# A change to a kernel

A Trainium2 kernel in Tile. Each change is traced through the code before it is run; then its result is given, and at the end why.

## The inputs

From the reference program:

~~~python
D_MODEL = 1024
BATCH = 1
SEQ = 512
DEPTH = 1
MOBA_HEADS = 8
MOBA_HEAD_DIM = 64
MOBA_BLOCK = 256
MOBA_TOPK = 3
MOBA_QCHUNK = 64
SWA_Q_HEADS = 8
SWA_KV_HEADS = 2
SWA_HEAD_DIM = 64
SWA_WINDOW = 128
SWA_BLOCK = 128
MEM_HEADS = 4
MEM_HEAD_DIM = 128
MEM_LEN = 256
NUM_BUCKETS = 32
MAX_EXACT = NUM_BUCKETS // 2
REL_MAX_DISTANCE = 128
N_SELF_HEADS = MOBA_HEADS + SWA_Q_HEADS
FFN_HIDDEN = 2816
CONV_WIDTH = 3
RMS_EPS = 1e-6
MOBA_W = MOBA_HEADS * MOBA_HEAD_DIM
SWA_QW = SWA_Q_HEADS * SWA_HEAD_DIM
SWA_KVW = SWA_KV_HEADS * SWA_HEAD_DIM
MEM_W = MEM_HEADS * MEM_HEAD_DIM
IN_SPLITS = (MOBA_W, MOBA_W, MOBA_W, SWA_QW, SWA_KVW, SWA_KVW, MEM_W, D_MODEL, D_MODEL, D_MODEL)
IN_WIDTH = 3 * MOBA_W + SWA_QW + 2 * SWA_KVW + MEM_W + 3 * D_MODEL
kernel_name = "hybrid_moba_swa_mem_convffn"
_drawn_inputs = setup_inputs
def setup_inputs(seed: int = 0) -> dict:
    key = jax.random.key(seed)
    ks = jax.random.split(key, 20)
    L, D, F = DEPTH, D_MODEL, FFN_HIDDEN
    return {
        "x": _normal(ks[0], (BATCH, SEQ, D), 1.0),
        "mem": _normal(ks[1], (BATCH, MEM_LEN, D), 1.0),
        "norm_mix_pre": 1.0 + _normal(ks[2], (L, D), 0.05),
        "norm_mix_post": 1.0 + _normal(ks[3], (L, D), 0.05),
        "norm_ffn_pre": 1.0 + _normal(ks[4], (L, D), 0.05),
        "norm_ffn_post": 1.0 + _normal(ks[5], (L, D), 0.05),
        "norm_mem": 1.0 + _normal(ks[6], (L, D), 0.05),
        "w_in": _normal(ks[7], (L, D, IN_WIDTH), D ** -0.5),
        "rel_bias": _normal(ks[8], (NUM_BUCKETS, N_SELF_HEADS), 0.3),
        "swa_sinks": _normal(ks[9], (L, SWA_Q_HEADS), 1.0),
        "w_mem_kv": _normal(ks[10], (L, D, 2 * MEM_W), D ** -0.5),
        "w_branch_moba": _normal(ks[11], (L, MOBA_W, D), MOBA_W ** -0.5),
        "w_branch_swa": _normal(ks[12], (L, SWA_QW, D), SWA_QW ** -0.5),
        "w_branch_mem": _normal(ks[13], (L, MEM_W, D), MEM_W ** -0.5),
        "w_out": _normal(ks[14], (L, D, D), D ** -0.5),
        "w_ffn_up": _normal(ks[15], (L, D, 2 * F), D ** -0.5),
        "ffn_conv_w": _normal(ks[16], (L, CONV_WIDTH, 2 * F), CONV_WIDTH ** -0.5),
        "ffn_conv_b": _normal(ks[17], (L, 2 * F), 0.02),
        "w_ffn_down": _normal(ks[18], (L, F, D), F ** -0.5),
    }
def setup_inputs(seed=0):
    import zlib
    import numpy as np
    out = dict(_drawn_inputs(seed))
    spreads = {}
    factors = {'ffn_conv_b': 3.461}
    for name, (base, spread) in spreads.items():
        noise = np.random.default_rng([zlib.crc32(name.encode()), seed]).standard_normal(out[name].shape)
        drawn = base * np.exp(spread * noise) if base else spread * noise
        out[name] = __import__('jax').numpy.asarray(drawn.astype(out[name].dtype))
    for name, factor in factors.items():
        out[name] = (out[name] * factor).astype(out[name].dtype)
    return out
~~~

## The kernel

This version passes the check below.

~~~python
import math
from contextlib import ExitStack
import numpy as np
import concourse.bass as bass
import concourse.tile as tile
from concourse import mybir
from concourse.masks import make_identity
from concourse._compat import with_exitstack
F32 = mybir.dt.float32
F32R = mybir.dt.float32r
AF = mybir.ActivationFunctionType
ALU = mybir.AluOpType
AX = mybir.AxisListType
PSUM = bass.MemoryType.PSUM
DRAM = bass.MemoryType.DRAM
P = 128
SEQ = 512
D = 1024
KD = D // P
TT = SEQ // P
MEM_LEN = 256
FH = 2816
NF = FH // P
EPS = 1e-6
BIG = 1e30
VLEN = 640
EARLY = 4
NG = 5
NS = 4 * NG
C_QMB, C_KMB, C_VMB, C_QSW, C_KSW, C_QME = 0, 512, 1024, 1536, 2048, 2304
C_GMB, C_GSW, C_GME = 2816, 3840, 4864
@with_exitstack
def tile_hybrid_layer(
    ctx: ExitStack,
    tc: tile.TileContext,
    x, mem, norm_mix_pre, norm_mix_post, norm_ffn_pre, norm_ffn_post, norm_mem,
    w_in, rel_bias, swa_sinks, w_mem_kv, w_branch_moba, w_branch_swa, w_branch_mem,
    w_out, w_ffn_up, ffn_conv_w, ffn_conv_b, w_ffn_down,
    onehot, maskrow, out,
):
    nc = tc.nc
    act, dve, pool, pe, sp = nc.scalar, nc.vector, nc.gpsimd, nc.tensor, nc.sync
    x2, mem2, out2 = x[0], mem[0], out[0]
    win, wkv = w_in[0], w_mem_kv[0]
    cp = ctx.enter_context(tc.tile_pool(name="cp", bufs=1))
    wp = ctx.enter_context(tc.tile_pool(name="wp", bufs=3))
    mp = ctx.enter_context(tc.tile_pool(name="mp", bufs=2))
    pp = ctx.enter_context(tc.tile_pool(name="pp", bufs=2, space=PSUM))
    dr = ctx.enter_context(tc.tile_pool(name="dr", bufs=1, space=DRAM))
    ctx.enter_context(tc.manual_schedule(engines={mybir.EngineType.PE}))
    ap_stack = ExitStack()
    ap = ap_stack.enter_context(tc.tile_pool(name="ap", bufs=2))
    count = [0]
    def T(pool_, shape, dt, tag, bufs=None):
        count[0] += 1
        kw = {} if bufs is None else {"bufs": bufs}
        return pool_.tile(shape, dt, tag=tag, name=f"{tag}_{count[0]}", **kw)
    def PT(tag):
        return T(pp, [P, 512], F32, tag, {"pj": 2, "s": 3, "t": 2, "o": 1}[tag])
    def ring():
        return T(ap, [P, 512], F32R, "r", 23)
    def oring():
        return T(ap, [P, 512], F32R, "oT", 16)
    def tiny(n):
        return T(cp, [P, n], F32, f"tiny{n}", 12)
    def split(hi, lo, src, scale=None, eng=dve):
        if scale is None:
            act.activation(hi, src, AF.Copy)
            eng.tensor_tensor(lo, src, hi.bitcast(F32), op=ALU.subtract)
        else:
            act.activation(hi, src, AF.Copy, scale=scale)
            dve.scalar_tensor_tensor(lo, src, scale, hi.bitcast(F32), op0=ALU.mult, op1=ALU.subtract)
    stream = []
    units = {}
    issued = [0]
    on_pool = set()
    def issue(upto):
        while issued[0] <= min(upto, len(stream) - 1):
            i = issued[0]
            src, into = stream[i]
            k, c = src.shape[0] // P, src.shape[1]
            raw = T(wp, [P, 1024], F32, "raw", 4)
            view = raw[:].rearrange("p (k c) -> p k c", k=k)
            sp.dma_start(view, src.rearrange("(k p) c -> p k c", p=P))
            if into is None:
                dst = [(T(wp, [P, 1024], F32R, "whi", 3)[:], T(wp, [P, 1024], F32R, "wlo", 3)[:])]
            else:
                dst = into()
            hi, lo = [], []
            n = max(1, k // len(dst))
            for j, (a, b) in enumerate(dst):
                a3, b3 = (w.rearrange("p (k c) -> p k c", k=n) for w in (a, b))
                part = view[:, j * n : (j + 1) * n, :] if k > 1 else view[:, :, j * c // len(dst) : (j + 1) * c // len(dst)]
                split(a3, b3, part, eng=pool if i in on_pool else dve)
                hi += [a3[:, q, :] for q in range(n)]
                lo += [b3[:, q, :] for q in range(n)]
            units[i] = (hi, lo)
            issued[0] += 1
    def block(src, into=None):
        stream.append((src, into))
        return len(stream) - 1
    def unit(i, ahead=2):
        issue(i + ahead)
        return units[i]
    def mm3(ps, wh, wl, xh, xl, start, stop):
        pe.matmul(ps, wh, xh, start=start, stop=False)
        pe.matmul(ps, wh, xl, start=False, stop=False)
        pe.matmul(ps, wl, xh, start=False, stop=stop)
    def product(idx, c0, act_h, act_l, kc, evac, n=SEQ, every=2, ahead=2):
        u = unit(idx, ahead)
        ps = PT("pj")
        for k in range(kc):
            mm3(ps[:, 0:n], u[0][k][:, c0 : c0 + P], u[1][k][:, c0 : c0 + P], act_h(k), act_l(k), k == 0, k == kc - 1)
            if (k + 1) % every == 0:
                if k == kc - 1:
                    evac(ps)
                yield
    class Filler:
        def __init__(self):
            self.tasks = []
            self.at = 0
            self.gen = None
        def add(self, name, *args, **kw):
            self.tasks.append((name, lambda: product(*args, **kw)))
        def add_gen(self, name, make):
            self.tasks.append((name, make))
        def step(self, n):
            for _ in range(n):
                for p_ in pending:
                    p_[0] += 1
                while self.at < len(self.tasks):
                    if self.gen is None:
                        self.gen = self.tasks[self.at][1]()
                    try:
                        next(self.gen)
                        break
                    except StopIteration:
                        self.gen = None
                        self.at += 1
        def until(self, name):
            last = max(i for i, t in enumerate(self.tasks) if t[0] == name)
            while self.at <= last:
                self.step(1)
    fill = Filler()
    pending = []
    def later(f):
        pending.append([0, f])
    def flush(age=2):
        while pending and pending[0][0] >= age:
            pending.pop(0)[1]()
    col = lambda c: block(win[:, c : c + P])
    def merge_blocks(gcol, wb, c2):
        return [col(gcol + (2 * c2 + j) * P) for j in range(2)] + [block(wb[:, c2 * 256 : c2 * 256 + 256])]
    def moba_blocks(pr):
        return [col(c + pr * P) for c in (C_KMB, C_QMB, C_VMB)]
    b_mem = [block(wkv[:, c * P : (c + 1) * P]) for c in range(4)]
    b_mem += [block(wkv[k * 256 : (k + 1) * 256, 512:1024]) for k in range(4)]
    b_qme = [col(C_QME + h * P) for h in range(4)]
    b_ksw, b_vsw = col(C_KSW), col(C_KSW + P)
    b_qsw = [col(C_QSW + pr * P) for pr in range(4)]
    b_gme = [merge_blocks(C_GME, w_branch_mem[0], c2) for c2 in range(4)]
    b_mb = [moba_blocks(0)]
    b_gsw = []
    for pr in range(1, 4):
        b_mb.append(moba_blocks(pr))
        b_gsw.append(merge_blocks(C_GSW, w_branch_swa[0], pr - 1))
    b_gsw.append(merge_blocks(C_GSW, w_branch_swa[0], 3))
    b_gmb = [merge_blocks(C_GMB, w_branch_moba[0], c2) for c2 in range(4)]
    b_up = [None] * (2 * NF)
    def up_block(i, into=None):
        c = i // 2 + NF * (i % 2)
        b_up[i] = block(w_ffn_up[0][:, c * P : (c + 1) * P], into)
    b_out = []
    out_home = {3: ring, 4: oring, 5: oring, 6: oring, 7: oring}
    for k in range(KD):
        home = out_home.get(k)
        b_out.append(block(w_out[0][k * P : (k + 1) * P, :], home and (lambda home=home: [(home()[:], home()[:]) for _ in range(2)])))
    up_block(0, lambda: [tuple(T(mp, [P, 1280], F32R, "P", 2)[:, 0:1024] for _ in range(2))])
    up_block(1, lambda: [tuple(T(ap, [P, 512], F32R, "pt", 5)[:] for _ in range(2)) for _ in range(2)])
    for i in range(2, 2 * NF):
        up_block(i)
    on_pool.update(b_mem[:3] + b_up[:3])
    issue(0)
    mem_t = []
    for t in range(2):
        mem_t.append([T(mp, [P, 512], F32, "mx", 8)[:] for _ in range(2)])
        for h in range(2):
            sp.dma_start(mem_t[t][h], mem2[t * P : (t + 1) * P, h * 512 : (h + 1) * 512])
    gains = T(mp, [P, 512], F32, "gt", 2)
    for j, g in enumerate((norm_mem, norm_mix_pre, norm_ffn_pre)):
        act.dma_start(gains[8 * j : 8 * j + 8, 0:P], g[0].rearrange("(k p) -> k p", p=P))
    ident = T(cp, [P, P], F32, "ident")
    make_identity(nc, ident)
    mhalf = T(cp, [P, 4], F32, "mhalf")
    pool.memset(mhalf[:], -0.5)
    def root(ss, r=None):
        v, r = tiny(1), tiny(1) if r is None else r
        dve.scalar_tensor_tensor(v[:], ss[:, 0:1], EPS, ss[:, 1:2], op0=ALU.add, op1=ALU.add)
        pool.tensor_tensor(r[:], v[:], mhalf[:, 0:1], op=ALU.pow)
        return r
    def rstd(halves, r=None):
        ss = tiny(2)
        junk = [T(mp, [P, 512], F32, "o", 3) for _ in range(2)]
        act.activation(junk[0][:], halves[0], AF.Square, scale=1.0 / math.sqrt(D), accum_out=ss[:, 0:1])
        dve.scalar_tensor_tensor(junk[1][:], halves[1], 1.0 / D, halves[1], op0=ALU.mult, op1=ALU.mult, accum_out=ss[:, 1:2])
        return root(ss, r)
    def norm_rows(halves):
        r = rstd(halves)
        dve.tensor_scalar(halves[0], halves[0], r[:], None, op0=ALU.mult)
        act.activation(halves[1], halves[1], AF.Copy, scale=r[:])
    def transposed(rows, k, tag, hi, lo, gcol):
        ps = PT(tag)
        n = len(rows) * P
        for t, halves in enumerate(rows):
            pe.transpose(ps[:, t * P : (t + 1) * P], halves[k // 4][:, (k % 4) * P : (k % 4 + 1) * P], ident[:])
        split(hi, lo, ps[:, 0:n], gam[:, gcol + k : gcol + k + 1])
    psg = PT("t")
    pe.transpose(psg[:, 0:24], gains[0:24, 0:P], ident[0:24, 0:24])
    gam = T(cp, [P, 24], F32, "gam")
    dve.tensor_copy(gam[:], psg[:, 0:24])
    crow = ffn_conv_w.rearrange("l t (c p) -> (l t c) p", p=P)
    brow = ffn_conv_b.rearrange("l (c p) -> (l c) p", p=P)
    memT = [oring() for _ in range(KD)]
    mem_h = lambda k: memT[k][:, 0:MEM_LEN]
    mem_l = lambda k: memT[k][:, MEM_LEN:SEQ]
    k_me, v_me = {}, []
    mem_sc = [T(cp, [P, 1], F32, f"mem_sc{t}") for t in range(2)]
    mem_r = T(mp, [P, 512], F32, "gt", 2)
    ones = mem_r[:, MEM_LEN : MEM_LEN + P]
    pool.memset(ones, 1.0)
    def mem_rows():
        ps = PT("o")
        for t in range(2):
            diag = T(mp, [P, 512], F32, "op", 2)
            dve.tensor_scalar(diag[:, 0:P], ident[:], rstd(mem_t[t], mem_sc[t])[:], None, op0=ALU.mult)
            pe.matmul(ps[:, t * P : (t + 1) * P], ones, diag[:, 0:P], start=True, stop=True)
        dve.tensor_copy(mem_r[:, 0:MEM_LEN], ps[:, 0:MEM_LEN])
    def scaled(ps):
        vs = T(mp, [P, 512], F32, "o", 3)
        dve.tensor_tensor(vs[:, 0:MEM_LEN], ps[:, 0:MEM_LEN], mem_r[:, 0:MEM_LEN], op=ALU.mult)
        return vs
    def keep_k_me(h):
        def f(ps):
            vs = scaled(ps)
            kt = ring()
            split(kt[:, 0:MEM_LEN], kt[:, MEM_LEN:SEQ], vs[:, 0:MEM_LEN])
            k_me[h] = kt
        return f
    def values_mem():
        banks = [PT("t") for _ in range(2)]
        for k in range(KD):
            u = unit(b_mem[4 + k // 2], 2)
            for t in range(2):
                xh, xl = mem_h(k)[:, t * P : (t + 1) * P], mem_l(k)[:, t * P : (t + 1) * P]
                pe.matmul(banks[t][:], xh, u[0][k % 2], start=k == 0, stop=False)
                pe.matmul(banks[t][:], xh, u[1][k % 2], start=False, stop=False)
                pe.matmul(banks[t][:], xl, u[0][k % 2], start=False, stop=k == KD - 1)
            if k == KD - 1:
                for t in range(2):
                    vh, vl = ring(), ring()
                    split(vh[:], vl[:], banks[t][:], mem_sc[t][:])
                    v_me.append((vh, vl))
            yield
    mem_turn = lambda k: transposed(mem_t, k, "ststs"[k % 5], mem_h(k), mem_l(k), 0)
    for h in range(4):
        fill.add(f"kme{h}", b_mem[h], 0, mem_h, mem_l, KD, keep_k_me(h), n=MEM_LEN, every=2 if h else 1, ahead=2 if h else 0)
    for k in range(5):
        mem_turn(k)
    for k in range(5, KD):
        fill.step(1)
        mem_turn(k)
    mem_rows()
    fill.until("kme0")
    issue(3)
    x_t = []
    for t in range(TT):
        if t < 2:
            x_t.append([T(mp, [P, 512], F32, "mx", 8)[:] for _ in range(2)])
        else:
            xt = T(mp, [P, 1280], F32, "P", 2)
            x_t.append([xt[:, 0:512], xt[:, 512:1024]])
        for h in range(2):
            sp.dma_start(x_t[t][h], x2[t * P : (t + 1) * P, h * 512 : (h + 1) * 512])
    fill.add_gen("vme", values_mem)
    for t in range(TT):
        fill.until(f"kme{max(0, t - 1)}")
        norm_rows(x_t[t])
    fill.until("kme3")
    hTh = T(mp, [P, KD, SEQ], F32R, "hT", 2)
    hTl = T(mp, [P, KD, SEQ], F32R, "hT", 2)
    ra, rb_ = T(mp, [P, 512], F32, "op", 2), T(mp, [P, 512], F32, "gt", 2)
    sp.dma_start(ra[:, 0:P], crow[0:P, :])
    sp.dma_start(rb_[0:4, 0:P], crow[P:132, :])
    sp.dma_start(rb_[4:48, 0:P], brow)
    for h in range(4):
        fill.step(1)
        transposed(x_t, 2 * h, "s", hTh[:, 2 * h, :], hTl[:, 2 * h, :], 8)
        fill.step(1)
        transposed(x_t, 2 * h + 1, "s", hTh[:, 2 * h + 1, :], hTl[:, 2 * h + 1, :], 8)
    psc = PT("o")
    pe.transpose(psc[:, 0:P], ra[:, 0:P], ident[:])
    pe.transpose(psc[:, P:176], rb_[0:48, 0:P], ident[0:48, 0:48])
    convw = T(cp, [P, 176], F32, "convw")
    dve.tensor_copy(convw[:], psc[:, 0:176])
    h_h = lambda k: hTh[:, k, :]
    h_l = lambda k: hTl[:, k, :]
    oh = T(mp, [P, 1280], F32, "P", 2)
    sp.dma_start(oh[:, 0:VLEN], onehot)
    rb = T(mp, [P, 512], F32, "o", 3)
    pool.memset(rb[:, 0:P], 0.0)
    sp.dma_start(rb[0:32, 0:16], rel_bias)
    mrow = T(mp, [P, 1280], F32, "P", 2)
    sp.dma_start(mrow[0:16, 0:VLEN], maskrow)
    sink = T(cp, [P, 8], F32, "sink")
    nsink = T(cp, [P, 8], F32, "nsink")
    sp.dma_start(sink[:], bass.AP(tensor=swa_sinks.tensor, offset=swa_sinks.offset, ap=[[0, P], [1, 8]]))
    bvec = dr.tile([16, VLEN], F32, name="bvec")
    def bias_rows():
        for c0, c1 in ((0, 512), (512, VLEN)):
            ps = PT("t")
            pe.matmul(ps[:, 0 : c1 - c0], rb[:, 0:P], oh[:, c0:c1], start=True, stop=True)
            dve.scalar_tensor_tensor(mrow[0:16, c0:c1], ps[0:16, 0 : c1 - c0], -1.0, mrow[0:16, c0:c1], op0=ALU.mult, op1=ALU.add)
        sp.dma_start(bvec[:], mrow[0:16, 0:VLEN])
    bias_tiles = {}
    def bias_tile(head):
        n = 512 if head < 8 else 256
        tb = T(ap, [P, 512], F32, "tb", 2)
        sp.dma_start(tb[:, 0:n], bass.AP(tensor=bvec.tensor, offset=bvec.offset + head * VLEN, ap=[[1, P], [1, n]]))
        bias_tiles[head] = tb
    got = {}
    def q_pair(name):
        def f(ps):
            qa, qb = ring(), ring()
            for q, s, o in ((qa, 0, 64), (qb, 64, 0)):
                act.activation(q[s : s + 64], ps[s : s + 64], AF.Copy, scale=-0.125)
                dve.scalar_tensor_tensor(q[o : o + 64], ps[s : s + 64], -0.125, q[s : s + 64].bitcast(F32), op0=ALU.mult, op1=ALU.subtract)
            got[name] = (qa, qb)
        return f
    def k_pair(name):
        def f(ps):
            res = []
            pr_ = ps[:, ::-1]
            for s, o in ((0, 64), (64, 0)):
                kh, kl = ring(), ring()
                act.activation(kh[s : s + 64], pr_[s : s + 64], AF.Copy)
                dve.tensor_tensor(kl[s : s + 64], pr_[s : s + 64], kh[s : s + 64].bitcast(F32), op=ALU.subtract)
                act.activation(kh[o : o + 64], kh[s : s + 64].bitcast(F32), AF.Copy)
                dve.tensor_copy(kl[o : o + 64], kl[s : s + 64].bitcast(F32))
                res.append((kh, kl))
            got[name] = res
        return f
    def v_pair(name):
        def f(ps):
            vs = T(mp, [P, 512], F32, "o", 3)
            act.activation(vs[:], ps[:, ::-1], AF.Copy)
            def turn():
                pt = PT("s")
                for b in range(TT):
                    pe.transpose(pt[:, b * P : (b + 1) * P], vs[:, b * P : (b + 1) * P], ident[:])
                p3 = pt[:].rearrange("p (b c) -> p b c", b=TT)
                res = []
                for j in range(2):
                    v3 = ring()[:].rearrange("p (b c) -> p b c", b=TT)
                    split(v3[:, :, 0:64], v3[:, :, 64:128], p3[:, :, j * 64 : (j + 1) * 64])
                    res.append(v3)
                got[name] = res
            later(turn)
        return f
    def normalize(pt_, offs, sums):
        rc = tiny(4)
        dve.reciprocal(rc[:], sums[:])
        for i, (o, n) in enumerate(offs):
            dve.tensor_scalar(pt_[:, o : o + n], pt_[:, o : o + n], rc[:, i : i + 1], None, op0=ALU.mult)
    def transpose_out(blocks):
        n = len(blocks) * P
        ps = PT("t")
        for i, b in enumerate(blocks):
            pe.transpose(ps[:, i * P : (i + 1) * P], b, ident[:])
        hi = T(ap, [P, 512], F32R, "pt", 5)
        lo = T(ap, [P, 512], F32R, "pt", 5)
        split(hi[:, 0:n], lo[:, 0:n], ps[:, 0:n])
        return hi, lo
    def pv(po, v3, b, o0, pair, m0, n, first=False, last=False):
        pe.matmul(po[:, o0 : o0 + n], v3[:, 3 - b, :], pair[0][:, m0 : m0 + n], start=first, stop=False, skip_group_check=True)
        pe.matmul(po[:, o0 : o0 + n], v3[:, 3 - b, :], pair[1][:, m0 : m0 + n], start=False, stop=last, skip_group_check=True)
    def o_half(po, opair, s):
        tmp = T(mp, [P, 512], F32, "o", 3)
        act.activation(tmp[0:64], po[64:128], AF.Copy)
        dve.tensor_tensor(opair[s : s + 64], po[0:64], tmp[0:64], op=ALU.add)
    def o_split(src):
        oh_, ol_ = oring(), oring()
        split(oh_[:], ol_[:], src)
        return oh_, ol_
    def self_scores(q, kk, i, k0, n, tb, dst, limit, mn, sm):
        ps = PT("s")
        for j in range(2):
            pe.matmul(ps[:, 0:n], q[:, i * P : (i + 1) * P], kk[j][:, k0 : k0 + n], start=j == 0, stop=j == 1)
        dve.tensor_tensor_reduce(dst, ps[:, 0:n], tb[:, 0:n], 1.0, limit, ALU.add, ALU.min, mn[:, i : i + 1])
        act.activation(dst, dst, AF.Exp, bias=mn[:, i : i + 1], scale=-1.0, accum_out=sm[:, i : i + 1])
    def moba_head(head, q, kk, v3, opair, s0):
        offs = [(0, 128), (128, 256), (384, 384), (768, 512)]
        p_ = T(mp, [P, 1280], F32, "P", 2)
        mn, sm = tiny(4), tiny(4)
        blk = lambda i, b: p_[:, offs[i][0] + (i - b) * P : offs[i][0] + (i - b + 1) * P]
        def score(i):
            o, n = offs[i]
            self_scores(q, kk, i, 512 - n, n, bias_tiles[head], p_[:, o : o + n], 3e38, mn, sm)
        for i in (3, 2, 1):
            score(i)
        yield
        score(0)
        normalize(p_, offs, sm)
        yield
        t0 = transpose_out([blk(i, 0) for i in range(4)])
        t1 = transpose_out([blk(1, 1), blk(2, 1), blk(3, 1), blk(3, 3)])
        yield
        po = PT("o")
        pv(po, v3, 0, 0, t0, 0, 512, first=True)
        t2 = transpose_out([blk(2, 2), blk(3, 2)])
        pv(po, v3, 1, 128, t1, 0, 384)
        pv(po, v3, 3, 384, t1, 384, 128)
        yield
        pv(po, v3, 2, 256, t2, 0, 256, last=True)
        o_half(po, opair, s0)
        yield
    def swa_head(head, q, kk, v3, opair, s0):
        offs = [(0, 128), (128, 256), (384, 256), (640, 256)]
        p_ = T(mp, [P, 1280], F32, "P", 2)
        mn, sm, es = tiny(4), tiny(4), tiny(4)
        blk = lambda i, b: p_[:, offs[i][0] + (i - b) * P : offs[i][0] + (i - b + 1) * P]
        def score(i):
            o, n = offs[i]
            self_scores(q, kk, i, (3 - i) * P, n, bias_tiles[8 + head], p_[:, o : o + n], nsink[:, head : head + 1], mn, sm)
        for i in (3, 2, 1):
            score(i)
        yield
        score(0)
        act.activation(es[:], mn[:], AF.Exp, bias=sink[:, head : head + 1])
        dve.tensor_tensor(sm[:], sm[:], es[:], op=ALU.add)
        normalize(p_, offs, sm)
        yield
        t0 = transpose_out([blk(0, 0), blk(1, 0), blk(2, 2), blk(3, 2)])
        t1 = transpose_out([blk(1, 1), blk(2, 1), blk(3, 3)])
        yield
        po = PT("o")
        pv(po, v3, 0, 0, t0, 0, 256, first=True)
        pv(po, v3, 2, 256, t0, 256, 256)
        pv(po, v3, 1, 128, t1, 0, 256)
        pv(po, v3, 3, 384, t1, 256, 128, last=True)
        o_half(po, opair, s0)
        yield
    def mem_head(h, q, kt, out_):
        qh, ql = q
        p_ = T(mp, [P, 1280], F32, "P", 2)
        mn, sm = tiny(4), tiny(4)
        for g in range(2):
            ps = PT("s")
            for j in range(2):
                isl = slice((2 * g + j) * P, (2 * g + j + 1) * P)
                dst = ps[:, j * 256 : (j + 1) * 256]
                pe.matmul(dst, qh[:, isl], kt[:, 0:256], start=True, stop=False)
                pe.matmul(dst, qh[:, isl], kt[:, 256:512], start=False, stop=False)
                pe.matmul(dst, ql[:, isl], kt[:, 0:256], start=False, stop=True)
            dve.tensor_reduce(mn[:, 2 * g : 2 * g + 2], ps[:].rearrange("p (a b) -> p a b", a=2), axis=AX.X, op=ALU.min)
            for j in range(2):
                i = 2 * g + j
                act.activation(p_[:, i * 256 : (i + 1) * 256], ps[:, j * 256 : (j + 1) * 256], AF.Exp, bias=mn[:, i : i + 1], scale=-1.0, accum_out=sm[:, i : i + 1])
            yield
        normalize(p_, [(i * 256, 256) for i in range(4)], sm)
        pts = [transpose_out([p_[:, i * 256 + b * P : i * 256 + (b + 1) * P] for i in range(4)]) for b in range(2)]
        yield
        po = PT("o")
        for b in range(2):
            mm3(po[:], v_me[b][0][:, h * P : (h + 1) * P], v_me[b][1][:, h * P : (h + 1) * P], pts[b][0][:], pts[b][1][:], b == 0, b == 1)
        out_.append(o_split(po[:]))
        yield
    def drive(gen, steps):
        for n in steps:
            next(gen)
            fill.step(n)
            flush()
        assert next(gen, None) is None
    merged, mT, gates = [], [], {}
    def add_merge(branch, c2, blocks, oT):
        def gate(j):
            def f(ps):
                g = T(mp, [P, 512], F32, "gt", 2)
                act.activation(g[:], ps[:], AF.Tanh, scale=0.5)
                gates[j] = g
            return f
        def mix(j):
            def f(ps):
                g, c = gates[j], 2 * c2 + j
                if branch == 0:
                    m = T(mp, [P, 512], F32, "mx", 8)
                    merged.append(m)
                    dve.scalar_tensor_tensor(m[:], g[:], 1.0, ps[:], op0=ALU.add, op1=ALU.mult)
                else:
                    dve.scalar_tensor_tensor(g[:], g[:], 1.0, ps[:], op0=ALU.add, op1=ALU.mult)
                    pool.tensor_tensor(merged[c][:], merged[c][:], g[:], op=ALU.add)
                if branch == 2:
                    mh, ml = ring(), ring()
                    split(mh[:], ml[:], merged[c][:], 0.5)
                    mT.append((mh, ml))
            return f
        for j in range(2):
            fill.add(f"gate{branch}_{2 * c2 + j}", blocks[j], 0, h_h, h_l, KD, gate(j))
        for j in range(2):
            fill.add(f"mix{branch}_{2 * c2 + j}", blocks[2], j * P, lambda k: oT[k][0][:], lambda k: oT[k][1][:], 4, mix(j))
    o_me, o_sw, o_mb = [], [], []
    def q_mem(h):
        def f(ps):
            qh, ql = ring(), ring()
            split(qh[:], ql[:], ps[:], -1.0 / math.sqrt(128.0))
            got[f"qme{h}"] = (qh, ql)
        return f
    add = lambda name, idx, evac: fill.add(name, idx, 0, h_h, h_l, KD, evac)
    for h in range(4):
        add(f"qme{h}", b_qme[h], q_mem(h))
    add("ksw", b_ksw, k_pair("ksw"))
    add("vsw", b_vsw, v_pair("vsw"))
    for pr in range(4):
        add(f"qsw{pr}", b_qsw[pr], q_pair(f"qsw{pr}"))
    fill.until("qme0")
    flush(0)
    fill.until("qme1")
    bias_rows()
    for h in range(4):
        fill.until(f"qme{h}")
        drive(mem_head(h, got[f"qme{h}"], k_me[h], o_me), (2, 3, 2, 1))
    bias_tile(8)
    dve.tensor_scalar(nsink[:], sink[:], -1.0, None, op0=ALU.mult)
    for c2 in range(4):
        add_merge(0, c2, b_gme[c2], o_me)
    def add_moba(pr):
        for nm, idx, kind in zip("kqv", b_mb[pr], (k_pair, q_pair, v_pair)):
            add(f"{nm}mb{pr}", idx, kind(f"{nm}mb{pr}"))
    add_moba(0)
    for pr in range(4):
        fill.until(f"qsw{pr}")
        flush(0)
        opair = T(mp, [P, 512], F32, "op", 2)
        for j in range(2):
            h = 2 * pr + j
            bias_tile(8 + h + 1 if h < 7 else 0)
            drive(swa_head(h, got[f"qsw{pr}"][j], got["ksw"][h // 4], got["vsw"][h // 4], opair, 64 * j), (2, 3, 2, 0))
        o_sw.append(o_split(opair[:]))
    for pr in range(1, 4):
        add_moba(pr)
        add_merge(1, pr - 1, b_gsw[pr - 1], o_sw)
    add_merge(1, 3, b_gsw[3], o_sw)
    for c2 in range(4):
        add_merge(2, c2, b_gmb[c2], o_mb)
    for pr in range(4):
        fill.until(f"vmb{pr}")
        if len(pending):
            fill.step(2)
            flush(0)
            fill.step(1)
        opair = T(mp, [P, 512], F32, "op", 2)
        for j in range(2):
            h = 2 * pr + j
            if h < 7:
                bias_tile(h + 1)
            drive(moba_head(h, got[f"qmb{pr}"][j], got[f"kmb{pr}"][j], got[f"vmb{pr}"][j], opair, 64 * j), (2, 3, 2, 1, 0))
        o_mb.append(o_split(opair[:]))
    fill.until("mix2_7")
    gpost = [T(ap, [P, 512], F32, "tb", 2) for _ in range(2)]
    for h in range(2):
        sp.dma_start(gpost[h][:], bass.AP(tensor=norm_mix_post.tensor, offset=norm_mix_post.offset + h * 512, ap=[[0, P], [1, 512]]))
    x1 = {}
    h1l = T(mp, [P, KD, SEQ], F32R, "hT", 2)
    h1h = T(mp, [P, KD, SEQ], F32R, "hT", 2)
    def residual(t):
        x1[t] = [T(mp, [P, 512], F32, "mx", 8) for _ in range(2)]
        for h in range(2):
            sp.dma_start(x1[t][h][:], x2[t * P : (t + 1) * P, h * 512 : (h + 1) * 512])
    def post_norm(banks, gain):
        ss = tiny(2)
        ys = []
        for h in range(2):
            junk = T(mp, [P, 512], F32, "o", 3)
            act.activation(junk[:], banks[h], AF.Square, scale=1.0 / math.sqrt(D), accum_out=ss[:, h : h + 1])
            if h:
                r = root(ss)
            y = T(mp, [P, 512], F32, "gt" if h else "op", 2)
            dve.tensor_tensor(y[:], banks[h], gain[h][:], op=ALU.mult)
            ys.append(y)
        return r, ys
    def mix_norm(t, banks):
        r, ys = post_norm([b[:] for b in banks], gpost)
        for h in range(2):
            dve.scalar_tensor_tensor(x1[t][h][:], ys[h][:], r[:], x1[t][h][:], op0=ALU.mult, op1=ALU.add)
        r2 = rstd([a[:] for a in x1[t]])
        for h in range(2):
            dve.tensor_scalar(ys[h][:], x1[t][h][:], r2[:], None, op0=ALU.mult)
        return [y[:] for y in ys]
    def h1_turn(half, rows, k, tag):
        c = slice(half * 256, half * 256 + 256)
        transposed(rows, k, tag, h1h[:, k, c], h1l[:, k, c], 16)
    def out_block(banks, k, t):
        hs, ls = units[b_out[k]]
        a = slice(t * P, (t + 1) * P)
        mh, ml = mT[k]
        for h in range(2):
            wh, wl = (w[h] if len(w) == 2 else w[0][:, h * 512 : (h + 1) * 512] for w in (hs, ls))
            st, end = k == 0, k == KD - 1
            pe.matmul(banks[h][:], mh[:, a], wh, start=st, stop=False)
            pe.matmul(banks[h][:], mh[:, a], wl, start=False, stop=False)
            pe.matmul(banks[h][:], ml[:, a], wh, start=False, stop=end)
    rows = [[], []]
    banks = [[PT(tg) for tg in tags] for tags in ("ss", "tt")]
    for k in range(KD):
        issue(b_out[k] + 2)
        out_block(banks[0], k, 0)
        if k < KD - 2:
            out_block(banks[1], k, 1)
        if 2 <= k < 2 + TT:
            residual(k - 2)
    rows[0].append(mix_norm(0, banks[0]))
    for k in range(KD - 2, KD):
        out_block(banks[1], k, 1)
    rows[0].append(mix_norm(1, banks[1]))
    last = [[PT("pj"), PT("pj")], [PT(tg) for tg in "so"]]
    for t in range(2, TT):
        for k in range(KD):
            out_block(last[t - 2], k, t)
            if t == TT - 1:
                h1_turn(0, rows[0], k, "t")
        rows[1].append(mix_norm(t, last[t - 2]))
    turn1 = lambda k: h1_turn(1, rows[1], k, "totstoto"[k])
    early = {}
    for i in range(EARLY):
        ps = PT("s" if i < 2 else "pj")
        u = units[b_up[i]] if i < 2 else unit(b_up[i], 1)
        for k in range(KD):
            mm3(ps[:, 0:256], u[0][k], u[1][k], h1h[:, k, 0:256], h1l[:, k, 0:256], k == 0, k == KD - 1)
            if i == EARLY - 1 and k >= KD - 3:
                turn1(k - (KD - 3))
        early[i] = (ps, u)
    turn1(3)
    ap_stack.close()
    fp = ctx.enter_context(tc.tile_pool(name="fp", bufs=2))
    c_tile = lambda: T(fp, [P, 512], F32, "c", 4)
    c_next = [c_tile()]
    gpair = [T(fp, [P, 4, 2, 256], F32, "G", NG) for _ in range(NG)]
    gsum = [T(fp, [P, 3, 512], F32, "S", NG - 1)[:] for _ in range(NG - 1)]
    grest = T(fp, [P, NF - NS, SEQ], F32, "gN", 1)
    def quarters(d):
        return [[gpair[d][:, 2 * c + r].rearrange("p j c -> p (j c)") for r in range(2)] for c in range(2)]
    def sums(d):
        (a11, a12), (a21, a22) = quarters(d)
        s1, s2, s4 = (gsum[d][:, i, :] for i in range(3))
        pool.tensor_tensor(s1, a21, a22, op=ALU.subtract)
        pool.tensor_tensor(s2, s1, a11, op=ALU.subtract)
        pool.tensor_tensor(a21, a11, a21, op=ALU.subtract)
        pool.tensor_tensor(s4, a12, s2, op=ALU.add)
    def up_products(i):
        if i in early:
            ps, u = early[i]
            a = 256
        else:
            u = unit(b_up[i])
            ps = PT("t" if i < EARLY + 2 else "pj")
            a = 0
        for k in range(KD):
            mm3(ps[:, a:512], u[0][k], u[1][k], h1h[:, k, a:512], h1l[:, k, a:512], k == 0, k == KD - 1)
            yield ps
    def conv(i, ps):
        ch = i // 2 + NF * (i % 2)
        c = c_next.pop() if c_next else c_tile()
        act.activation(c[:], ps[:], AF.Identity, scale=convw[:, 88 + ch : 89 + ch], bias=convw[:, 132 + ch : 133 + ch])
        dve.scalar_tensor_tensor(c[:, 1:512], ps[:, 0:511], convw[:, 44 + ch : 45 + ch], c[:, 1:512], op0=ALU.mult, op1=ALU.add)
        dve.scalar_tensor_tensor(c[:, 2:512], ps[:, 0:510], convw[:, ch : ch + 1], c[:, 2:512], op0=ALU.mult, op1=ALU.add)
        return c
    for f in range(NF):
        if f == 0:
            for k, banks in enumerate(zip(up_products(0), up_products(1))):
                if k + 4 < KD:
                    turn1(k + 4)
            issue(b_up[EARLY + 1])
        else:
            banks = [list(up_products(2 * f))[-1]]
        cg = conv(2 * f, banks[0])
        act.activation(cg[:], cg[:], AF.Gelu_apprx_tanh)
        if f:
            banks.append(list(up_products(2 * f + 1))[-1])
            issue(b_up[min(2 * f + 3, 2 * NF - 1)])
        cv = conv(2 * f + 1, banks[1])
        if f < NS:
            halves2 = lambda ap: ap.rearrange("p (c n) -> p c n", c=2)
            pool.tensor_tensor(gpair[f // 4][:, f % 2 :: 2, f % 4 // 2, :], halves2(cg[:]), halves2(cv[:]), op=ALU.mult)
        else:
            pool.tensor_tensor(grest[:, f - NS, :], cg[:], cv[:], op=ALU.mult)
        if f < NS - 4 and f % 4 == 3:
            sums(f // 4)
    gffn = [T(fp, [P, 512], F32, "gffn", 2) for _ in range(2)]
    for h in range(2):
        sp.dma_start(gffn[h][:], bass.AP(tensor=norm_ffn_post.tensor, offset=norm_ffn_post.offset + h * 512, ap=[[0, P], [1, 512]]))
    wd = w_ffn_down[0]
    bank = {t: [PT(tg) for tg in tags] for t, tags in ((0, "st"), (1, "st"), (2, ("s", "pj")), (3, ("o", "pj")))}
    big = [T(mp, [P, KD * SEQ], F32, "hT", 2) for _ in range(2)]
    part = [b[:, q * 1024 : (q + 1) * 1024] for b in big for q in range(4)]
    raw2, last_chain = part[0:5], part[5]
    gsum.append(big[1][:, 2048 : 2048 + 1536].rearrange("p (a c) -> p a c", c=512))
    sums(NG - 1)
    keep = [T(mp, [P, 1280], F32, "P", 2) for _ in range(2)]
    s_ = [t[:, 0:512] for t in keep]
    z5 = [t[:, 512:1024] for t in keep]
    u2 = [c_tile()[:] for _ in range(2)]
    chain = {}
    def quarter(d, r, c):
        return wd[d * 512 : (d + 1) * 512, c * 512 : (c + 1) * 512].rearrange("(j r p) c -> r p j c", j=2, r=2)[r]
    two = lambda ap: ap.rearrange("p (j c) -> p j c", j=2)
    def add_in(tile_, d, r, c):
        pool.dma_start(two(tile_), quarter(d, r, c), accum_op=ALU.add)
    seq = [(n, d) for n in (1, 5, 6, 3, 7, 4) for d in range(NG)]
    seq += [(0, k) for k in range(NS, NF)] + [(2, d) for d in range(NG)]
    def fetch_down(i):
        n, d = seq[i]
        if n == 1:
            chain[d] = T(wp, [P, 1024], F32, "raw", 4)[:] if d < 4 else last_chain
            sp.dma_start(two(chain[d]), quarter(d, 0, 0))
        elif n == 3:
            act.dma_start(two(raw2[d]), quarter(d, 1, 1))
        elif n == 2:
            sp.dma_start(two(chain[d]), quarter(d, 1, 0))
        elif n == 0:
            sp.dma_start(raw2[d - NS], wd[d * P : (d + 1) * P, :])
    ready = {}
    fetched = [0]
    def prepare(i):
        while fetched[0] <= min(i + 3, len(seq) - 1):
            fetch_down(fetched[0])
            fetched[0] += 1
        n, d = seq[i]
        if n == 0:
            q = d - NS
            w = raw2[q]
            both = [T(fp, [P, 1536], F32R, "S", NG - 1) for _ in range(2)]
            wh, wl = (b[:, 0:1024] for b in both)
            xh, xl = (b[:, 1024:1536] for b in both)
            x = grest[:, q, :]
        else:
            w = raw2[d] if n in (3, 7) else chain[d]
            wh, wl = T(wp, [P, 1024], F32R, "whi", 3)[:], T(wp, [P, 1024], F32R, "wlo", 3)[:]
            xh, xl = T(fp, [P, 512], F32R, "xh", 3)[:], T(fp, [P, 512], F32R, "xl", 3)[:]
            (a11, a12), (a21, a22) = quarters(d)
            s1, s2, s4 = (gsum[d][:, q, :] for q in range(3))
            x = {1: a11, 2: a12, 3: s4, 4: a22, 5: s1, 6: s2, 7: a21}[n]
        split(wh, wl, w)
        split(xh, xl, x)
        if n in (1, 5):
            add_in(chain[d], d, *{1: (0, 1), 5: (1, 1)}[n])
        elif n == 3:
            add_in(raw2[d], d, 0, 1)
        elif n == 7:
            add_in(chain[d], d, 1, 0)
        ready[i] = (wh, wl, xh, xl)
    prepared = [0]
    def upto(i):
        while prepared[0] <= min(i, len(seq) - 1):
            prepare(prepared[0])
            prepared[0] += 1
    def down3(ps, xh, xl, wh, wl, st, end):
        pe.matmul(ps[:], xh, wh, start=st, stop=False, skip_group_check=True)
        pe.matmul(ps[:], xh, wl, start=False, stop=False, skip_group_check=True)
        pe.matmul(ps[:], xl, wh, start=False, stop=end, skip_group_check=True)
    def rest(t, h, end=True):
        c, a = slice(h * 512, (h + 1) * 512), slice(t * P, (t + 1) * P)
        for i in range(NG * 6, NG * 6 + NF - NS):
            wh, wl, xh, xl = ready[i]
            k = seq[i][1]
            down3(bank[t][h], xh[:, a], xl[:, a], wh[:, c], wl[:, c], k == NS and t > 1 and h == 1, end and k == NF - 1)
    sq = {t: tiny(2) for t in range(TT)}
    scaled_y = {}
    def finish(t, h, src):
        junk = T(mp, [P, 512], F32, "o", 3)
        act.activation(junk[:], src, AF.Square, scale=1.0 / math.sqrt(D), accum_out=sq[t][:, h : h + 1])
        y = T(mp, [P, 512], F32, "gt" if h else "op", 2)
        dve.tensor_tensor(y[:], src, gffn[h][:], op=ALU.mult)
        scaled_y[t, h] = y
    def put(t):
        r = root(sq[t])
        for h in range(2):
            y = scaled_y[t, h]
            dve.scalar_tensor_tensor(y[:], y[:], r[:], x1[t][h][:], op0=ALU.mult, op1=ALU.add)
            (sp if h else act).dma_start(out2[t * P : (t + 1) * P, h * 512 : (h + 1) * 512], y[:])
    into = {1: (0, 0), 2: (0, 0), 5: (0, 1), 3: (0, 1), 6: (2, 0), 7: (2, 0), 4: (2, 0)}
    for i, (n, d) in enumerate(seq):
        upto(i + 2)
        if n == 0:
            if d == NF - 1:
                for t in (2, 3):
                    for h in range(2):
                        rest(t, h)
                        part_ = z5[t - 2] if h else s_[t - 2]
                        dve.tensor_tensor(part_, part_, bank[t][h][:], op=ALU.add)
                        finish(t, h, part_)
                    put(t)
                for t in (0, 1):
                    rest(t, 1)
                    dve.tensor_tensor(u2[t], bank[t][1][:], u2[t], op=ALU.subtract)
                    finish(t, 1, u2[t])
            continue
        wh, wl, xh, xl = ready.pop(i)
        t0, h = into[n]
        last = n == 2 and d == NG - 1
        for j, p in ((0, 0), (1, 0), (0, 1), (1, 1)) if last else ((0, 0), (0, 1), (1, 0), (1, 1)):
            if last and p > j:
                rest(0, 0)
                finish(0, 0, bank[0][0][:])
                put(0)
            a, c = slice(j * 256 + p * P, j * 256 + (p + 1) * P), slice(j * 512, (j + 1) * 512)
            mid = n in (1, 5, 6, 7) and d == NG - 1 and j == 1
            down3(bank[t0 + p][h], xh[:, a], xl[:, a], wh[:, c], wl[:, c], n in (1, 5, 6) and d == 0 and j == 0, mid)
        if d == NG - 1:
            for p in range(2):
                if n == 1:
                    act.activation(s_[p], bank[p][0][:], AF.Copy)
                elif n == 5:
                    dve.tensor_tensor(z5[p], bank[p][1][:], s_[p], op=ALU.subtract)
                elif n == 6:
                    dve.tensor_tensor(u2[p], bank[2 + p][0][:], s_[p], op=ALU.add)
                elif n == 7:
                    dve.tensor_tensor(z5[p], z5[p], bank[2 + p][0][:], op=ALU.subtract)
    rest(1, 0)
    finish(1, 0, bank[1][0][:])
    put(1)
_INS = ["x", "mem", "norm_mix_pre", "norm_mix_post", "norm_ffn_pre", "norm_ffn_post", "norm_mem",
        "w_in", "rel_bias", "swa_sinks", "w_mem_kv", "w_branch_moba", "w_branch_swa", "w_branch_mem",
        "w_out", "w_ffn_up", "ffn_conv_w", "ffn_conv_b", "w_ffn_down"]
_OUTS = [((1, 512, 1024), "float32")]
def _shape_constants():
    c = np.arange(VLEN)
    dist = c - 127
    n = np.maximum(dist, 0)
    nf = np.maximum(n, 1).astype(np.float32)
    large = 16 + (np.log(nf / np.float32(16)) / np.float32(math.log(8.0)) * np.float32(16)).astype(np.int32)
    bucket = np.where(n < 16, n, np.minimum(large, 31))
    onehot = np.zeros((P, VLEN), np.float32)
    onehot[bucket, c] = 1.0
    mask = np.zeros((16, VLEN), np.float32)
    mask[:, dist < 0] = BIG
    mask[8:, dist >= 128] = BIG
    return {"onehot": onehot, "maskrow": mask}
def kernel(**inputs):
    import concourse.bacc as _bacc
    from concourse.bass_utils import run_bass_kernel_spmd as _run
    nc = _bacc.Bacc("TRN2", target_bir_lowering=False, num_devices=1)
    arrays, args = {}, []
    given = {n: np.ascontiguousarray(inputs[n]) for n in _INS}
    given.update(_shape_constants())
    for name, a in given.items():
        arrays[f"in_{name}_dram"] = a
        args.append(nc.dram_tensor(f"in_{name}_dram", a.shape, mybir.dt.from_np(a.dtype), kind="ExternalInput").ap())
    for i, (shape, dtype) in enumerate(_OUTS):
        args.append(nc.dram_tensor(f"out_{i}_dram", shape, mybir.dt.from_np(np.dtype(dtype)), kind="ExternalOutput").ap())
    with tile.TileContext(nc, schedule_with_timeline_sim=True) as tc:
        tile_hybrid_layer(tc, *args)
    r = _run(nc, [arrays], core_ids=[0])
    return r.results[0]["out_0_dram"]
~~~

## The check

Each version is built for the chip and then run in the instruction-level simulator with its race detector on. The run must end, and the outputs must be finite and agree with the reference within bounds. A version can fail by a data race, a semaphore race, a deadlock, NaN or inf, wrong values, a read of memory that it has not written, or a refusal by the build. The simulator fills memory that was never written with NaN and refuses most reads of bytes that still belong to an earlier tile. Tile gives a tile its slot at its first write; tiles of one tag take their slots in the order in which the code first writes them, while other ready work may be reordered; a deadlock over slots is found when the kernel is built.

## Change 1, to the kernel above

~~~diff
--- before.py
+++ after.py
@@ -74,14 +74,20 @@
     units = {}
     issued = [0]
     on_pool = set()
+    raws = {}
+    def fetch(i):
+        src = stream[i][0]
+        k = src.shape[0] // P
+        raws[i] = T(wp, [P, 1024], F32, "raw", 4)
+        sp.dma_start(raws[i][:].rearrange("p (k c) -> p k c", k=k), src.rearrange("(k p) c -> p k c", p=P))
     def issue(upto):
         while issued[0] <= min(upto, len(stream) - 1):
             i = issued[0]
             src, into = stream[i]
             k, c = src.shape[0] // P, src.shape[1]
-            raw = T(wp, [P, 1024], F32, "raw", 4)
-            view = raw[:].rearrange("p (k c) -> p k c", k=k)
-            sp.dma_start(view, src.rearrange("(k p) c -> p k c", p=P))
+            if i not in raws:
+                fetch(i)
+            view = raws.pop(i)[:].rearrange("p (k c) -> p k c", k=k)
             if into is None:
                 dst = [(T(wp, [P, 1024], F32R, "whi", 3)[:], T(wp, [P, 1024], F32R, "wlo", 3)[:])]
             else:
@@ -153,8 +159,7 @@
         return [col(gcol + (2 * c2 + j) * P) for j in range(2)] + [block(wb[:, c2 * 256 : c2 * 256 + 256])]
     def moba_blocks(pr):
         return [col(c + pr * P) for c in (C_KMB, C_QMB, C_VMB)]
-    b_mem = [block(wkv[:, c * P : (c + 1) * P]) for c in range(4)]
-    b_mem += [block(wkv[k * 256 : (k + 1) * 256, 512:1024]) for k in range(4)]
+    b_mem = [block(wkv[k * 256 : (k + 1) * 256, c : c + 512]) for c in (0, 512) for k in range(4)]
     b_qme = [col(C_QME + h * P) for h in range(4)]
     b_ksw, b_vsw = col(C_KSW), col(C_KSW + P)
     b_qsw = [col(C_QSW + pr * P) for pr in range(4)]
@@ -179,18 +184,36 @@
     up_block(1, lambda: [tuple(T(ap, [P, 512], F32R, "pt", 5)[:] for _ in range(2)) for _ in range(2)])
     for i in range(2, 2 * NF):
         up_block(i)
-    on_pool.update(b_mem[:3] + b_up[:3])
-    issue(0)
-    mem_t = []
-    for t in range(2):
-        mem_t.append([T(mp, [P, 512], F32, "mx", 8)[:] for _ in range(2)])
-        for h in range(2):
-            sp.dma_start(mem_t[t][h], mem2[t * P : (t + 1) * P, h * 512 : (h + 1) * 512])
-    gains = T(mp, [P, 512], F32, "gt", 2)
-    for j, g in enumerate((norm_mem, norm_mix_pre, norm_ffn_pre)):
-        act.dma_start(gains[8 * j : 8 * j + 8, 0:P], g[0].rearrange("(k p) -> k p", p=P))
+    on_pool.update([b_mem[3], b_mem[4]] + b_up[:3])
     ident = T(cp, [P, P], F32, "ident")
     make_identity(nc, ident)
+    opening = ExitStack()
+    opening.enter_context(tc.manual_schedule(engines={mybir.EngineType.DVE, mybir.EngineType.Activation}))
+    mem_t = [[T(mp, [P, 512], F32, "mx", 8)[:] for _ in range(2)] for _ in range(2)]
+    gains = T(mp, [P, 512], F32, "gt", 2)
+    first = [T(wp, [P, 1024], dt, tag, n) for dt, tag, n in ((F32, "raw", 4), (F32R, "whi", 3), (F32R, "wlo", 3))]
+    halves = [slice(0, 512), slice(512, 1024)]
+    def mem_rows_in(eng, t, h):
+        eng.dma_start(mem_t[t][h], mem2[t * P : (t + 1) * P, halves[h]])
+    sp_first = lambda k: wkv[k * P : (k + 1) * P, 0:512]
+    act.dma_start(gains[0:8, 0:P], norm_mem[0].rearrange("(k p) -> k p", p=P))
+    for t in range(2):
+        mem_rows_in(sp, t, 0)
+    for k in range(2):
+        sp.dma_start(first[0][:, halves[k]], sp_first(k))
+    for t in range(2):
+        mem_rows_in(sp, t, 1)
+    for i in range(1, 4):
+        fetch(i)
+    for j, g in enumerate((norm_mix_pre, norm_ffn_pre)):
+        sp.dma_start(gains[32 + 8 * j : 40 + 8 * j, 0:P], g[0].rearrange("(k p) -> k p", p=P))
+    issued[0] = 1
+    units[0] = tuple([w[:, c] for c in halves] for w in first[1:])
+    warm = PT("s")
+    def keep_warm(n):
+        for _ in range(n):
+            pe.transpose(warm[:, 0:P], ident[:], ident[:])
+    keep_warm(19)
     mhalf = T(cp, [P, 4], F32, "mhalf")
     pool.memset(mhalf[:], -0.5)
     def root(ss, r=None):
@@ -215,9 +238,9 @@
             pe.transpose(ps[:, t * P : (t + 1) * P], halves[k // 4][:, (k % 4) * P : (k % 4 + 1) * P], ident[:])
         split(hi, lo, ps[:, 0:n], gam[:, gcol + k : gcol + k + 1])
     psg = PT("t")
-    pe.transpose(psg[:, 0:24], gains[0:24, 0:P], ident[0:24, 0:24])
+    pe.transpose(psg[:, 0:8], gains[0:8, 0:P], ident[0:8, 0:8])
     gam = T(cp, [P, 24], F32, "gam")
-    dve.tensor_copy(gam[:], psg[:, 0:24])
+    dve.tensor_copy(gam[:, 0:8], psg[:, 0:8])
     crow = ffn_conv_w.rearrange("l t (c p) -> (l t c) p", p=P)
     brow = ffn_conv_b.rearrange("l (c p) -> (l c) p", p=P)
     memT = [oring() for _ in range(KD)]
@@ -228,12 +251,15 @@
     mem_r = T(mp, [P, 512], F32, "gt", 2)
     ones = mem_r[:, MEM_LEN : MEM_LEN + P]
     pool.memset(ones, 1.0)
+    diags = []
+    def mem_row_scale(t):
+        diag = T(mp, [P, 512], F32, "op", 2)
+        dve.tensor_scalar(diag[:, 0:P], ident[:], rstd(mem_t[t], mem_sc[t])[:], None, op0=ALU.mult)
+        diags.append(diag)
     def mem_rows():
         ps = PT("o")
         for t in range(2):
-            diag = T(mp, [P, 512], F32, "op", 2)
-            dve.tensor_scalar(diag[:, 0:P], ident[:], rstd(mem_t[t], mem_sc[t])[:], None, op0=ALU.mult)
-            pe.matmul(ps[:, t * P : (t + 1) * P], ones, diag[:, 0:P], start=True, stop=True)
+            pe.matmul(ps[:, t * P : (t + 1) * P], ones, diags[t][:, 0:P], start=True, stop=True)
         dve.tensor_copy(mem_r[:, 0:MEM_LEN], ps[:, 0:MEM_LEN])
     def scaled(ps):
         vs = T(mp, [P, 512], F32, "o", 3)
@@ -261,17 +287,20 @@
                     split(vh[:], vl[:], banks[t][:], mem_sc[t][:])
                     v_me.append((vh, vl))
             yield
-    mem_turn = lambda k: transposed(mem_t, k, "ststs"[k % 5], mem_h(k), mem_l(k), 0)
-    for h in range(4):
-        fill.add(f"kme{h}", b_mem[h], 0, mem_h, mem_l, KD, keep_k_me(h), n=MEM_LEN, every=2 if h else 1, ahead=2 if h else 0)
-    for k in range(5):
+    mem_turn = lambda k: transposed(mem_t, k, "tto"[k % 3], mem_h(k), mem_l(k), 0)
+    kbank = [PT(tg) for tg in ("s", "s", "pj", "pj")]
+    def keys_mem(k):
+        u = units[b_mem[k // 2]]
+        for h in range(4):
+            c = slice(h * P, (h + 1) * P)
+            mm3(kbank[h][:, 0:MEM_LEN], u[0][k % 2][:, c], u[1][k % 2][:, c], mem_h(k), mem_l(k), k == 0, k == KD - 1)
+    for k in range(4):
         mem_turn(k)
-    for k in range(5, KD):
-        fill.step(1)
-        mem_turn(k)
-    mem_rows()
-    fill.until("kme0")
-    issue(3)
+        if k < 2:
+            split(*(w[:, halves[k]] for w in (first[1], first[2], first[0])))
+        elif k == 2:
+            issue(1)
+    keep_warm(8)
     x_t = []
     for t in range(TT):
         if t < 2:
@@ -281,22 +310,43 @@
             x_t.append([xt[:, 0:512], xt[:, 512:1024]])
         for h in range(2):
             sp.dma_start(x_t[t][h], x2[t * P : (t + 1) * P, h * 512 : (h + 1) * 512])
+    for k in range(KD):
+        if k == KD - 1:
+            mem_rows()
+        keys_mem(k)
+        if k < 4:
+            mem_turn(k + 4)
+        if k in (1, 3):
+            issue(k // 2 + 2)
+        if k == 4:
+            psg2 = PT("t")
+            pe.transpose(psg2[:, 0:16], gains[32:48, 0:P], ident[32:48, 32:48])
+            dve.tensor_copy(gam[:, 8:24], psg2[:, 0:16])
+        if k in (3, 4):
+            mem_row_scale(k - 3)
+        if k in (5, 6):
+            norm_rows(x_t[k - 5])
+    issue(4)
+    norm_rows(x_t[2])
+    for h in range(2):
+        keep_k_me(h)(kbank[h])
+    issue(5)
+    for h in range(2, 4):
+        keep_k_me(h)(kbank[h])
+    norm_rows(x_t[3])
+    opening.close()
     fill.add_gen("vme", values_mem)
-    for t in range(TT):
-        fill.until(f"kme{max(0, t - 1)}")
-        norm_rows(x_t[t])
-    fill.until("kme3")
+    fill.step(2)
     hTh = T(mp, [P, KD, SEQ], F32R, "hT", 2)
     hTl = T(mp, [P, KD, SEQ], F32R, "hT", 2)
     ra, rb_ = T(mp, [P, 512], F32, "op", 2), T(mp, [P, 512], F32, "gt", 2)
     sp.dma_start(ra[:, 0:P], crow[0:P, :])
     sp.dma_start(rb_[0:4, 0:P], crow[P:132, :])
     sp.dma_start(rb_[4:48, 0:P], brow)
-    for h in range(4):
-        fill.step(1)
-        transposed(x_t, 2 * h, "s", hTh[:, 2 * h, :], hTl[:, 2 * h, :], 8)
-        fill.step(1)
-        transposed(x_t, 2 * h + 1, "s", hTh[:, 2 * h + 1, :], hTl[:, 2 * h + 1, :], 8)
+    for k in range(KD):
+        transposed(x_t, k, "s", hTh[:, k, :], hTl[:, k, :], 8)
+        if k < KD - 2:
+            fill.step(1)
     psc = PT("o")
     pe.transpose(psc[:, 0:P], ra[:, 0:P], ident[:])
     pe.transpose(psc[:, P:176], rb_[0:48, 0:P], ident[0:48, 0:48])
~~~

### Trace

1. The hunks in order.
 - (a) `fetch(i)` and `raws` are split out of `issue`; tag "raw" (4 slots).
 - (b) `b_mem` becomes eight blocks of 256 rows by 512 columns, the first four covering the key columns 0:512 and the last four 512:1024.
 - (c) The opening is rewritten: a nested `manual_schedule` for DVE and Activation, hand-loaded `first` tiles (raw, whi, wlo), `gains` in two pieces (rows 0:8 and 32:48), a `warm` bank of tag "s", and `keep_warm`.
 - (d) `psg` handles 8 columns only.
 - (e) `mem_row_scale` is split from `mem_rows`; tag "op".
 - (f) `kbank` takes tags s, s, pj, pj, for `keys_mem`; `mem_turn` runs with tags "tto".
 - (g) The new loop over k and the lines after it hold `psg2`, the issues, norms and evacuations.
 - (h) The value steps and the x transposes are re-interleaved.

2. `fetch`. In `issue`, `if i not in raws: fetch(i)` is followed by `raws.pop(i)`, so each index is loaded once. The DMA view uses `k=k` with k = 2, hence 2 × 512 = 1024 columns, the tile's width. Blocks 1, 2 and 3 are fetched early and `first[0]` is the fourth raw tile, so four slots are full. Raw number five is block 4, fetched in `issue(4)`. It needs the slot of `first[0]`, whose last readers are the two `split` calls at k = 0 and 1 of the first turn loop, well before. Closed.

3. Block 0 never goes through `issue`: `issued[0] = 1`. Who writes `units[0]`? `sp_first(k)` loads wkv rows 0:128 and 128:256, columns 0:512, into `halves[0]` and `halves[1]`. The splits write `first[1]` and `first[2]` from `first[0]` with hi, lo, src in the right positions. `units[0]` is ([hi0, hi1], [lo0, lo1]), the shape that `keys_mem` indexes as `u[0][k % 2][:, c]`. Rows and columns equal those of `b_mem[0]`. The stream still has eight b_mem entries, so all later indices are unchanged. Names `first` and `halves` meet only parameters and locals elsewhere, which shadow them harmlessly.

4. `keys_mem(k)` reads `units[k // 2]`. k = 0, 1: unit 0, split in the turn loop. k = 2: unit 1, from `issue(1)` at turn k = 2. k = 4: unit 2, from `issue(2)` at k = 1. k = 6: unit 3, from `issue(3)` at k = 3. No KeyError. whi/wlo have 3 slots: unit 3 takes unit 0's slot (last read in keys 1, issued after keys 3); unit 4 takes unit 1's (last read keys 3); unit 5 takes unit 2's (keys 5, issued after the loop). In `values_mem`, k = 0 issues 6 on unit 3's slot (keys 7 is earlier), k = 2 issues 7 on unit 4's (read at value steps 0, 1), k = 4 issues 8, k = 6 issues 9. Each reader precedes the rewriter in code order, so in-order PE, ACT and DVE form no cycle here.

5. memT coverage: turns 0..3 in the first loop; `mem_turn(k + 4)` at k = 0..3 gives 4..7. `keys_mem(4)` follows turn 7. Every read is written first.

6. PSUM. Tag s has 3 banks: warm, kbank0, kbank1, first written in that order. `keep_warm(8)` is before `keys_mem(0)`, so warm's last access is before the first x transpose, the fourth s tile. Tag pj: kbank2 and kbank3, both evacuated by `keep_k_me` before the qme products. Tag t has 2: psg, turns 0, 1, 3, 4, 6, 7, psg2, then the two value banks; each is read by its own split or copy at once. Tag o has 1: turns 2 and 5, `mem_rows`, psc. Turn 5 is at k = 1 and `mem_rows` at k = 7, each read before the next. The four key groups sit in four different banks, so the `start` at k = 0 of one cannot clear another's bits; the Trainium skill, "PSUM — Partial Sum Buffer", limits the clear to the bank written. Warm is never read; its repeated writes come from one engine, in order.

7. The mixed reading of a bank: can the warm transposes collide with an evacuating engine? Nothing else touches that bank while warm lives. No.

8. `psg2` transposes `gains[32:48, 0:P]` with `ident[32:48, 32:48]`. Both operands start at partition 32, a legal row-tile start, and that square of the identity is itself an identity of 16. Output is 128 partitions by 16 columns. The two SP DMAs fill rows 32:40 and 40:48 over columns 0:P, exactly what is read. Does a different row tile share the bank with another PE write? psg2 is the only live tile in its bank, and its predecessor there was released after its readers, so the row-tile warning of the PSUM page is not met. The copy puts norm_mix_pre at gam 8:16 and norm_ffn_pre at 16:24, matching the later gcol values 8 and 16. gam 0:8 is written before turn 0. The x transposes come after k = 4. Closed.

9. Row scale. `mem_row_scale` runs at k = 3 and 4 and fills `diags` and `mem_sc`; `mem_rows` at k = 7 reads both diags. Tag op: two diags, then `ra` third, written by DMA after the `mem_rows` matmuls. Tag gt: gains, mem_r, then `rb_`, which takes gains' slot after psg2. `ones` is memset by Pool on mem_r. `keep_k_me` reads mem_r 0:256 after the copy in `mem_rows`. Its multiply has one PSUM and one SBUF tensor, which is legal. `mem_sc` is written before the value split.

10. Tag mx: four mem and four x tiles fill eight slots, none waiting. Tag P: x_t[2] and x_t[3], then `oh` after the x transposes. In the rewritten opening the SBUF "o" tiles (3) are junk or vs, each done with immediately. ring order: four k_me then four value tiles, as the constants allow. No tag changed shape or count, so space does not grow.

11. In-order DVE and Activation: could a fixed order close a cycle through Pool? `root` goes DVE, Pool pow, DVE; the Pool part needs only earlier DVE work (`mhalf` is a Pool memset). The Pool lo-splits for blocks 3 and 4 need ACT's hi and the raw tile, both earlier, and write SBUF only. All dependences and slot waits found point backward in code order. How nested `manual_schedule` contexts combine is not printed; the inner one closes before the outer, and no verdict can rest on that.

12. x path: x_t loads precede `norm_rows` at k = 5, 6 and after the loop; all four are normalised before the transposes. Value steps: 2 before, then one for k = 0..5, in total 8, so the last step writes `v_me` for both t, before `mem_head` needs it. The unexhausted generator is retired by the next `fill.step`. No remaining `until("kme…")` call survives: all were removed with their tasks.

13. Values: keys sum the same k order with the same hi/lo products, into columns 0:256. Head h uses columns h*128 of the key half. Same numbers as before.

14. Weighing: no fault was found. The riskiest new access is the psg2 transpose from partition 32, closed by the matching identity square and the two SP DMAs on rows 32:48. Next is slot order under the new fixed engine order, closed by steps 4, 6 and 10. The remaining doubt is the nesting of the schedule contexts. The forecast is that the version runs to its end with right values.

Verdict before the run: it passes the check (chance of passing: 84 in 100).

### Result

The version passed the check.

## Why change 1 passed

A near version deadlocked:

~~~text
DeadlockException: Deadlock detected!
Tile o_34_160 (needed by I-161, InstMatmult from kernel.py::238) is waiting for a slot of tag 'o' of pool 'pp' (bufs=1); all of that tag's slots are held by o_13_104.
Tile gt_106_447 (needed by I-449, InstDMACopy from kernel.py::344) is waiting for a slot of tag 'gt' of pool 'mp' (bufs=2); all of that tag's slots are held by gt_27_140, gt_6_85.
Tile P_130_574 (needed by I-575, InstDMACopy from kernel.py::358) is waiting for a slot of tag 'P' of pool 'mp' (bufs=2); all of that tag's slots are held by P_42_190, P_43_193.
[cut]
~~~

From that version to this one:

~~~diff
--- before.py
+++ after.py
@@ -210,5 +210,5 @@
     issued[0] = 1
     units[0] = tuple([w[:, c] for c in halves] for w in first[1:])
-    warm = PT("o")
+    warm = PT("s")
     def keep_warm(n):
         for _ in range(n):
~~~

The easiest place to break is the bank held by `warm`. It is written by `keep_warm(19)` and again by `keep_warm(8)`, which stands after the loop of four `mem_turn` calls. Its slot therefore cannot be freed before that loop has run on the PE, whose order is fixed by `manual_schedule`.

Turn k = 2 takes `"tto"[k % 3]`, tag "o", which `PT` gives one slot. With `warm = PT("o")`, that transpose needs the slot of `warm`, while the release of `warm` needs `keep_warm(8)`, later on the same PE order. The message names this pair: counting the `T` calls gives `ident` 1, `gains` 6, `warm` 13, `mem_r` 27, `kbank` 28 to 31, turns 0 and 1 as 32 and 33, and turn 2 as 34. So `o_34_160`, needed by I-161, waits for `o_13_104`. The waits of `gt_106_447` and `P_130_574` are likely downstream, since the readers that free their slots come later.

`warm = PT("s")` keeps it right. Tag "s" has 3 slots, for `warm` and two `kbank` tiles, and the turns no longer use "s". The fourth "s" tile is the first x transpose, after `keep_warm(8)`. The rule on slots comes from the code, the check's text and the message.

The trace in hindsight. The forecast was right. Step 6 decided it: it listed "warm, kbank0, kbank1" in the 3 slots of "s" and placed the last write of `warm` before the fourth "s" tile. It also listed turns 2 and 5, `mem_rows` and `psc` on the single "o" slot, which is the fact that makes the near version fail. Step 6 says too much where it has each "t" tile read at once: the two value banks are read only after the last of their eight k steps, and no other "t" tile is written in between. Recounted: eight value steps (2 + 6), the whi/wlo reuse in step 4, eight "mx" tiles.

Step 14 ranked `psg2` as riskiest; the near run points to the slot order that it put second. Step 11 left the nesting of `manual_schedule` open as unprinted; the pass settles that it builds and runs here. The pass settles nothing about row tiles on the chip.

To carry over. When a scratch PSUM tile is written again later in a fixed PE order, find its last write and check that no tile needing its slot is first written before it, above all where the tag has one slot.
